# A change to a kernel

A Trainium2 kernel in raw Bass. Each change is traced through the code before it is run; then its result is given, and at the end why.

## The inputs

From the reference program:

~~~python
D_MODEL = 1024
BATCH = 1
SEQ = 2048
DEPTH = 1
CHUNK = 64
EXPAND = 2
D_MIX = EXPAND * D_MODEL
D_ATTN = D_MIX // 2
D_RET = D_MIX - D_ATTN
ATT_HEAD_DIM = 64
ATT_HEADS = D_ATTN // ATT_HEAD_DIM
ATT_KV_HEADS = 4
ATT_GROUP = ATT_HEADS // ATT_KV_HEADS
WINDOW = 128
WINDOW_CHUNKS = WINDOW // CHUNK
RET_HEADS = 8
RET_V_DIM = D_RET // RET_HEADS
RET_QK_DIM = RET_V_DIM // 2
EPS = 1e-6
SPLIT_SIZES = (
    D_ATTN,
    ATT_KV_HEADS * ATT_HEAD_DIM,
    ATT_KV_HEADS * ATT_HEAD_DIM,
    D_ATTN,
    RET_HEADS * RET_QK_DIM,
    RET_HEADS * RET_QK_DIM,
    D_RET,
    D_RET,
)
D_IN_PROJ = sum(SPLIT_SIZES)
SPLIT_POINTS = tuple(sum(SPLIT_SIZES[:i + 1]) for i in range(len(SPLIT_SIZES) - 1))
kernel_name = "hybrid_swa_retention_block"
_drawn_inputs = setup_inputs
def setup_inputs(seed: int = 0) -> dict:
    key = jax.random.key(seed)
    ks = jax.random.split(key, 8)
    f32 = jnp.float32
    x = jax.random.normal(ks[0], (BATCH, SEQ, D_MODEL), f32)
    norm_gain = 1.0 + 0.02 * jax.random.normal(ks[1], (D_MODEL,), f32)
    w_in = jax.random.normal(ks[2], (D_MODEL, D_IN_PROJ), f32) * D_MODEL ** -0.5
    q_norm_gain = 1.0 + 0.02 * jax.random.normal(ks[3], (ATT_HEAD_DIM,), f32)
    k_norm_gain = 1.0 + 0.02 * jax.random.normal(ks[4], (ATT_HEAD_DIM,), f32)
    sink_logits = 0.5 * jax.random.normal(ks[5], (ATT_HEADS,), f32)
    ret_norm_gain = 1.0 + 0.02 * jax.random.normal(ks[6], (D_RET,), f32)
    w_out = jax.random.normal(ks[7], (D_MIX, D_MODEL), f32) * D_MIX ** -0.5
    return {"x": x, "norm_gain": norm_gain, "w_in": w_in, "q_norm_gain": q_norm_gain,
            "k_norm_gain": k_norm_gain, "sink_logits": sink_logits,
            "ret_norm_gain": ret_norm_gain, "w_out": w_out}
def setup_inputs(seed=0):
    import zlib
    import numpy as np
    out = dict(_drawn_inputs(seed))
    spreads = {}
    factors = {'norm_gain': 3.077,
     'q_norm_gain': 8.0,
     'k_norm_gain': 8.0,
     'sink_logits': 8.0,
     'ret_norm_gain': 7.063}
    for name, (base, spread) in spreads.items():
        noise = np.random.default_rng([zlib.crc32(name.encode()), seed]).standard_normal(out[name].shape)
        drawn = base * np.exp(spread * noise) if base else spread * noise
        out[name] = __import__('jax').numpy.asarray(drawn.astype(out[name].dtype))
    for name, factor in factors.items():
        out[name] = (out[name] * factor).astype(out[name].dtype)
    return out
~~~

## The kernel

This version passes the check below. Parts that the changes do not touch are left out, as marked.

~~~python
from contextlib import ExitStack
import concourse.bass as bass
from concourse import mybir
F32 = mybir.dt.float32
F32R = mybir.dt.float32r
ALU = mybir.AluOpType
ACT = mybir.ActivationFunctionType
AX = mybir.AxisListType
P = 128
SEQ, DM = 2048, 1024
CHUNK = 64
HD = 64
HEADS, KVH = 16, 4
RET_HEADS, RV = 8, 128
EPS = 1e-6
BLK = 512
NB = SEQ // BLK
NT = BLK // P
KT = DM // P
NU = KVH
C_AQ, C_AK, C_AV, C_AG, C_RQ, C_RK, C_RV, C_RG = 0, 1024, 1280, 1536, 2560, 3072, 3584, 4608
D_ATTN = 1024
J_QKV, J_AG, J_RQ, J_RK, J_RVG, J_OUT, JOBS = 0, 4, 6, 7, 8, 12, 20
# ... lines 24 to 26 left out
W_DMAS = [3, 3, 2, 1]
STEPS = {
    3: [("TQ", 0)], 4: [("TQ", 1)], 5: [("TQ", 2), ("S", 0)], 6: [("TQ", 3), ("S", 1)],
    7: [("PT", 0), ("S", 2)], 8: [("PT", 1), ("PV", 0), ("S", 3)],
# ... lines 31 to 39 stand in the diff
def build(nc, x, norm_gain, w_in, q_gain, k_gain, sinks, ret_gain, w_out, c_bias0, c_bias, c_ret, c_ident, out):
    w_in_v = w_in.rearrange("(k p) n -> p k n", p=P)
    w_out_v = w_out.rearrange("(k p) n -> p k n", p=P)
    sinks_v = sinks.rearrange("(h a) -> a h", a=2)
    with ExitStack() as ctx:
        def sb(name, shape, dt=F32):
            return ctx.enter_context(nc.sbuf_tensor(name, shape, dt))
        def pb(name):
            return ctx.enter_context(nc.psum_tensor(name, [P, 512], F32))
        def sem(name):
            return ctx.enter_context(nc.semaphore(name))
# ... lines 51 to 57 stand in the diff
        sx = sb("sx", [P, 2 * BLK])
        xbuf = [gate, sx]
        th = sb("th", [P, BLK])
        raw = sb("raw", [P, 2, 384])
        qn = sb("qn", [P, 2, 384])
        qS = sb("qS", [P, NT, 4, P], F32R)
        kHH, kLL = sb("kHH", [P, CHUNK + BLK], F32R), sb("kLL", [P, CHUNK + BLK], F32R)
        voH, voL = sb("voH", [P, NT, HD], F32R), sb("voL", [P, NT, HD], F32R)
        veH, veL = sb("veH", [P, NT, HD], F32R), sb("veL", [P, NT, HD], F32R)
        kcar = sb("kcar", [P, NU, 2, CHUNK], F32R)
# ... lines 68 to 70 left out
        bias = sb("bias", [P, 768])
        sink, nsink = sb("sink", [P, 2]), sb("nsink", [P, 2])
        m4, nm4, d4, den, es, rc = (sb(n_, [P, 4]) for n_ in ("m4", "nm4", "d4", "den", "es", "rc"))
        ss, ms, rstd = sb("ss", [P, 5]), sb("ms", [P, 5]), sb("rstd", [P, 5])
        mhalf = sb("mhalf", [P, 8])
        rqH, rqL = sb("rqH", [P, 2, BLK], F32R), sb("rqL", [P, 2, BLK], F32R)
        rkH, rkL = sb("rkH", [P, BLK], F32R), sb("rkL", [P, BLK], F32R)
        kr = sb("kr", [P, BLK])
# ... lines 79 to 86 left out
        cret = sb("cret", [P, 513])
        cD, cwq, cwk, cg = cret[:, 0:256], cret[:, 256:384], cret[:, 384:512], cret[:, 512:513]
        gain = sb("gain", [P, 2 * RV])
        ident = sb("ident", [P, P])
        ngain = sb("ngain", [P, KT])
        qkg = sb("qkg", [P, 2])
# ... lines 93 to 107 stand in the diff
            for dst, src in ((ident[:, :], c_ident), (ngain[:, :], norm_gain.rearrange("(k p) -> p k", p=P))):
                sp.dma_start(dst, src, allow_slow_non_contiguous=True).then_inc(S["s_ident"], 16)
            for half in range(2):
# ... lines 111 to 163 stand in the diff
            pool.sem_inc(S["s_wl"], CREDIT_WL)
            pool.wait_ge(S["s_mhalf"], 1)
            def wl(n, p, subs):
# ... lines 167 to 194 stand in the diff
            def wh(n, p, subs):
                for s in subs:
                    c = s // 2
                    if s == subs[0]:
# ... lines 199 to 208 stand in the diff
                    act.wait_ge(S["s_qn"], nth(n, 4, t - 2))
                act.activation(raw[:, t % 2], jb[t % 2][:, 0:384], ACT.Copy).then_inc(S["s_raw"], 1)
                act.wait_ge(S["s_raw"], nth(n, 4, t))
                if t >= 1:
                    act.wait_ge(S["s_ms"], nth(n, 4, t - 1))
                act.activation(th[:, 0:320], raw[:, t % 2, 0:320], ACT.Square).then_inc(S["s_sq"], 1)
                act.activation(voH[:, t], raw[:, t % 2, 320:384], ACT.Copy).then_inc(S["s_voh"], 1)
            def tqh(n, t):
                act.wait_ge(S["s_tq"], nth(n, 4, t))
# ... lines 218 to 221 left out
                act.activation(kHH[:, CHUNK + t * P:CHUNK + (t + 1) * P], tr[:, 256:384], ACT.Copy,
                               scale=qkg[:, 1:2]).then_inc(S["s_tqh"], 1)
            def ag(n, i):
                act.wait_ge(S["s_job"], nth(n, JOBS, J_AG + i) + CREDIT_JOB)
                if i == 0:
                    act.wait_ge(S["s_ms"], nth(n, 4, 3))
                else:
                    act.wait_ge(S["s_gate"], nth(n, 2, 0))
                act.activation(th[:, :], jb[i % 2][:, :], ACT.Tanh, scale=0.5).then_inc(S["s_agt"], 1)
            def exps(n, t):
                act.wait_ge(S["s_nm"], nth(n, 4, t))
                for i in range(4):
                    v = sx[:, (t % 2) * 512 + i * P:(t % 2) * 512 + (i + 1) * P]
                    act.activation(v, v, ACT.Exp, bias=nm4[:, i:i + 1], accum_out=den[:, i:i + 1])
                act.activation(es[:, :], d4[:, :], ACT.Exp).then_inc(S["s_exp"], 1)
            def pth(n, t):
                act.wait_ge(S["s_pt"], nth(n, 4, t))
                if t >= 1:
                    act.wait_ge(S["s_pv"], nth(n, 4, t - 1))
                act.activation(pTH[:, :], ptb[:, :], ACT.Copy).then_inc(S["s_pth"], 1)
            def rqh(n):
                act.wait_ge(S["s_qpr"], nth(n, 1, 0))
                for a in range(2):
                    rows = slice(a * 64, a * 64 + 64)
                    i = act.activation(rqH[rows, a], th[rows, :], ACT.Copy)
                i.then_inc(S["s_rqh"], 1)
            def rk(n):
                act.wait_ge(S["s_job"], nth(n, JOBS, J_RK) + CREDIT_JOB)
                act.activation(kr[:, :], jb[1][:, :], ACT.Copy)
                act.activation(rkH[:, :], jb[1][:, :], ACT.Copy).then_inc(S["s_rkh"], 1)
            def rvg(n, t):
# ... lines 253 to 261 left out
            def mixh(n, t):
                act.wait_ge(S["s_mixr"], nth(n, 4, t))
                act.activation(mxH[:, 0:2, t * P:(t + 1) * P], mixr[:, :, :], ACT.Copy).then_inc(S["s_mixh"], 1)
            def kwh_ah(n, t):
                act.wait_ge(S["s_kw"], nth(n, 4, t))
                if t >= 1:
                    act.wait_ge(S["s_i"], nth(n, 4, t - 1))
                act.activation(kwH[:, :], kwr[:, :], ACT.Copy).then_inc(S["s_kwh"], 1)
                act.wait_ge(S["s_am"], nth(n, 4, t))
                act.activation(aH[:, :], amr[:, :], ACT.Copy).then_inc(S["s_ah"], 1)
            def rh(n, t):
                if t == 0:
                    act.wait_ge(S["s_rcur"], nth(n, 1, 0))
                else:
                    act.wait_ge(S["s_rupd"], nth(n, 4, t - 1) + CREDIT_UPD)
                act.activation(rH[:, :], rcur[:, :], ACT.Copy).then_inc(S["s_rh"], 1)
            def ocopy(n, t):
                act.wait_ge(S["s_rupd"], nth(n, 4, t) + CREDIT_UPD)
                if t >= 1:
                    act.wait_ge(S["s_mr"], nth(n, 4, t - 1))
                act.activation(oraw[:, :, :], ro[:, 0:256].rearrange("p (h e) -> p h e", h=2), ACT.Copy
                               ).then_inc(S["s_oc"], 1)
            def mth(n, t):
# ... lines 285 to 335 stand in the diff
            v.memset(rqH[:, :, :].bitcast(F32), 0.0).then_inc(S["s_zero"], 1)
            v.memset(rqL[:, :, :].bitcast(F32), 0.0).then_inc(S["s_zero"], 1)
            v.memset(kcar[:, :, :, :].bitcast(F32), 0.0).then_inc(S["s_zero"], 1)
            v.memset(vcar[:, :, :, :].bitcast(F32), 0.0).then_inc(S["s_zero"], 1)
# ... lines 340 to 345 stand in the diff
            def carry_in(n, u):
                v.wait_ge(S["s_carry"], n + 1)
                v.wait_ge(S["s_rupd"], 4 * n + CREDIT_UPD)
                v.wait_ge(S["s_cattn"], 64 * n + 64)
                v.tensor_scalar(nsink[:, :], sink[:, :], -1.0, None, ALU.mult).then_inc(S["s_nsink"], 1)
                v.tensor_copy(kHH[:, 0:CHUNK], kcar[:, bass.ds(u, 1), 0].rearrange("p o c -> p (o c)").bitcast(F32))
                v.tensor_copy(kLL[:, 0:CHUNK], kcar[:, bass.ds(u, 1), 1].rearrange("p o c -> p (o c)").bitcast(F32))
# ... lines 353 to 355 left out
                v.tensor_copy(rcur[:, :], rst[:, bass.ds(u, 1)].rearrange("p o c -> p (o c)")).then_inc(S["s_rcur"], 1)
            def qkv(n, u, t):
                v.wait_ge(S["s_sq"], nth(n, 4, t))
                link(v.tensor_reduce(ss[:, :], th[:, 0:320].rearrange("p (h d) -> p h d", d=HD), AX.X, ALU.add))
                v.tensor_scalar(ms[:, :], ss[:, :], 1.0 / HD, EPS, ALU.mult, ALU.add).then_inc(S["s_ms"], 1)
                v.wait_ge(S["s_voh"], nth(n, 4, t))
# ... lines 362 to 377 left out
            def tql(n, t):
# ... lines 379 to 385 left out
                cols = slice(CHUNK + t * P, CHUNK + (t + 1) * P)
# ... lines 387 to 389 left out
            def part1(n, t):
# ... lines 391 to 413 left out
            def agg(n, i):
                v.wait_ge(S["s_agt"], nth(n, 2, i))
                v.scalar_tensor_tensor(out=gate[:, i * 512:(i + 1) * 512], in0=th[:, :], scalar=1.0, in1=jb[i % 2][:, :],
                                       op0=ALU.add, op1=ALU.mult).then_inc(S["s_gate"], 1)
            def ptl(n, t):
                v.wait_ge(S["s_pth"], nth(n, 4, t))
                sub(pTL[:, :], ptb[:, :], pTH[:, :]).then_inc(S["s_ptl"], 1)
# ... lines 421 to 433 left out
            def mixl(n, t):
                v.wait_ge(S["s_mixh"], nth(n, 4, t))
                sub(mxL[:, 0:2, t * P:(t + 1) * P], mixr[:, :, :], mxH[:, 0:2, t * P:(t + 1) * P]
                    ).then_inc(S["s_mixl"], 1)
            def rq_decay(n):
                v.wait_ge(S["s_job"], nth(n, JOBS, J_RQ) + CREDIT_JOB)
                v.wait_ge(S["s_cret"], 32 * n + 32)
                v.tensor_tensor(th[:, :].rearrange("p (t i) -> p t i", i=P),
                                jb[0][:, :].rearrange("p (t i) -> p t i", i=P),
                                cwq.unsqueeze(1).broadcast_to([P, NT, P]), ALU.mult).then_inc(S["s_qpr"], 1)
            def rql(n):
                v.wait_ge(S["s_rqh"], nth(n, 1, 0))
                for a in range(2):
                    rows = slice(a * 64, a * 64 + 64)
                    i = sub(rqL[rows, a], th[rows, :], rqH[rows, a])
                i.then_inc(S["s_rql"], 1)
            def rkl(n):
                v.wait_ge(S["s_rkh"], nth(n, 1, 0))
                sub(rkL[:, :], jb[1][:, :], rkH[:, :]).then_inc(S["s_rkl"], 1)
            def rvg(n, t):
                v.wait_ge(S["s_rvt"], nth(n, 4, t))
                bank, g = jb[t % 2], gg[:, t % 2]
# ... lines 456 to 458 left out
                v.scalar_tensor_tensor(out=g, in0=th[:, 0:256], scalar=1.0, in1=bank[:, 256:512], op0=ALU.add,
                                       op1=ALU.mult).then_inc(S["s_rvg"], 1)
            def kw_am(n, t):
# ... lines 462 to 465 left out
                v.tensor_tensor(kwr[:, :], tr[:, 0:128], cwk, ALU.mult).then_inc(S["s_kw"], 1)
                v.wait_ge(S["s_a"], nth(n, 4, t))
                v.tensor_tensor(amr[:, :], ab[:, 0:256], cD, ALU.mult).then_inc(S["s_am"], 1)
            def kwl_al(n, t):
                v.wait_ge(S["s_kwh"], nth(n, 4, t))
                sub(kwL[:, :], kwr[:, :], kwH[:, :]).then_inc(S["s_kwl"], 1)
                v.wait_ge(S["s_ah"], nth(n, 4, t))
                sub(aL[:, :], amr[:, :], aH[:, :]).then_inc(S["s_al"], 1)
            def rl(n, t):
                v.wait_ge(S["s_rh"], nth(n, 4, t))
                sub(rL[:, :], rcur[:, :], rH[:, :]).then_inc(S["s_rl"], 1)
            def rupd(n, t, u=None):
                v.wait_ge(S["s_i"], nth(n, 4, t))
                for a in range(2):
                    rows = slice(a * 64, a * 64 + 64)
                    new = rcur[rows, :] if t < NT - 1 else rst[rows, bass.ds(u, 1)].rearrange("p o c -> p (o c)")
# ... lines 482 to 488 stand in the diff
                link(i)
                v.scalar_tensor_tensor(out=gg[:, t % 2], in0=gg[:, t % 2], scalar=0.5, in1=gain[:, :], op0=ALU.mult,
                                       op1=ALU.mult)
                for h in range(2):
# ... lines 493 to 498 stand in the diff
                link(i)
                if t >= 1:
                    v.wait_ge(S["s_mt"], nth(n, 4, t - 1))
                v.tensor_tensor(mr[:, :, :], oraw[:, :, :], gg[:, t % 2].rearrange("p (h e) -> p h e", h=2), ALU.mult
                                ).then_inc(S["s_mr"], 1)
            def mtl(n, t):
                v.wait_ge(S["s_mth"], nth(n, 4, t))
                sub(mxL[:, 2:4, t * P:(t + 1) * P], tr[:, 0:256].rearrange("p (h q) -> p h q", h=2),
                    mxH[:, 2:4, t * P:(t + 1) * P]).then_inc(S["s_mtl"], 1)
            def add(n, b, i):
                v.wait_ge(S["s_job"], nth(n, JOBS, J_OUT + i) + CREDIT_JOB)
                if i == 0:
                    v.wait_ge(S["s_accin"], 16 * b + 16)
# ... lines 512 to 563 stand in the diff
            pe.wait_ge(S["s_ident"], 96)
            def mm3(o, pairs):
                last = len(pairs) - 1
# ... lines 567 to 571 left out
            def bank_free(n, j):
                if j < 2:
                    pe.wait_ge(S["s_acc"], n * 8 + (6 + j + 1))
                elif j < 6:
                    pe.wait_ge(S["s_raw"], nth(n, 4, j - 2))
                elif j < 8:
                    pe.wait_ge(S["s_gate"], nth(n, 2, j - 6))
                elif j == 8:
                    pe.wait_ge(S["s_qpr"], nth(n, 1, 0))
                elif j == 9:
                    pe.wait_ge(S["s_rkl"], nth(n, 1, 0))
                elif j < 14:
                    pe.wait_ge(S["s_rvg"], nth(n, 4, j - 10))
                else:
# ... lines 586 to 593 stand in the diff
                    pairs = []
                    for k in range(KT):
                        if j < J_AG or j >= J_RVG:
                            t = j if j < J_AG else j - J_RVG
                            cols = slice(t * P, (t + 1) * P)
# ... lines 599 to 605 left out
                    first = j in (J_QKV, J_AG, J_RVG)
                else:
# ... lines 608 to 612 left out
                    cols = slice(t * P, (t + 1) * P)
# ... lines 614 to 616 left out
                    first = t == 0
# ... lines 618 to 661 left out
            def PV(n, t):
# ... lines 663 to 665 left out
                for pos in range(2):
# ... lines 667 to 669 left out
                    cols = slice(pos * 256, pos * 256 + 256)
# ... lines 671 to 683 left out
            def A(n, t):
# ... lines 685 to 689 left out
                cols = slice(t * P, (t + 1) * P)
# ... lines 691 to 693 left out
            def I(n, t):
# ... lines 695 to 700 left out
                cols = slice(t * P, (t + 1) * P)
# ... lines 702 to 707 left out
            def MT(n, t):
# ... lines 709 to 711 left out
                else:
                    pe.wait_ge(S["s_mtl"], nth(n, 4, t - 1))
                for h in range(2):
# ... lines 715 to 737 stand in the diff
    import concourse.bacc as bacc
    from concourse.bass_utils import run_bass_kernel_spmd as run
    f32 = np.float32
    slopes = (2.0 ** (-8.0 * (np.arange(HEADS) + 1.0) / HEADS)).astype(f32)
    q = np.arange(CHUNK)[:, None]
    ki = np.arange(2 * CHUNK)[None, :]
    dist = np.abs(q + CHUNK - ki).astype(f32)
    even = np.concatenate([dist[:, CHUNK:], dist[:, :CHUNK]], axis=1)
    c_bias = np.zeros((KVH, P, 512), f32)
    c_bias0 = np.zeros((NB, KVH, P, 256), f32)
# ... lines 748 to 756 left out
    c_ret = np.zeros((NU, P, 513), f32)
    i = np.arange(P)
    scale = HD ** -0.5
    for h in range(RET_HEADS):
        u, a = h // 2, h % 2
        g = 1.0 - 2.0 ** (-5.0 - h)
        di = g ** np.abs(i[None, :] - i[:, None]) * (i[:, None] // CHUNK <= i[None, :] // CHUNK)
        c_ret[u, :, a * P:(a + 1) * P] = scale * di * g ** (-(i[None, :] + 1.0))
        rows = slice(64 * a, 64 * a + 64)
# ... lines 766 to 772 stand in the diff
    args = [nc.dram_tensor(n, a.shape, F32, kind="ExternalInput").ap() for n, a in arrays.items()]
    out = nc.dram_tensor("out_dram", _OUT_SHAPE, F32, kind="ExternalOutput").ap()
    build(nc, *args, out)
    r = run(nc, [arrays], core_ids=[0])
    return r.results[0]["out_dram"]
~~~

## The check

Each version is built for the chip and then run in the instruction-level simulator with its race detector on. The run must end, and the outputs must be finite and agree with the reference within bounds. A version can fail by a data race, a semaphore race, a deadlock, NaN or inf, wrong values, a read of memory that it has not written, or a refusal by the build. The simulator fills memory that was never written with NaN and refuses most reads of bytes that still belong to an earlier tile. The race detector takes semaphore waits and drains, with what follows from them, as order. Queue order serves between TensorE's matmuls and transposes, except in the row-tile case below; on another engine it does not order a compute instruction's write after an earlier compute instruction's read, whatever the distance. It also counts as data races, when nothing orders them, two engines on one PSUM bank and 32-partition quadrant, reads included; two matmuls from different row tiles of one tiling mode into one bank and quadrant; and two Pool instructions in which different Q7 cores both read or both write the same 16 partitions, the cores being counted from each operand's start partition. A wait on an engine's compute instruction covers its earlier compute instructions. Most reads of SBUF or PSUM bytes last written under another tensor's name are refused, padding included.

## Change 1, to the kernel above

~~~diff
--- before.py
+++ after.py
@@ -31,9 +31,11 @@
     9: [("PT", 2), ("PV", 1), ("KT", 0), ("A", 0)],
     10: [("PT", 3), ("PV", 2), ("I", 0), ("KT", 1), ("A", 1)],
     11: [("PV", 3), ("I", 1), ("KT", 2), ("A", 2), ("MT", 0)],
-    12: [("I", 2), ("KT", 3), ("A", 3), ("MT", 1)],
-    14: [("I", 3), ("MT", 2)], 16: [("MT", 3)],
+    12: [("I", 2), ("KT", 3), ("A", 3)],
+    13: [("I", 3), ("MT", 1)], 15: [("MT", 2)], 17: [("MT", 3)],
 }
+X_STEPS = {15: 0, 16: 1, 18: 2, 20: 3}
+STAGES = 4
 CREDIT_JOB, CREDIT_ACC, CREDIT_SAVE, CREDIT_UPD, CREDIT_WL = JOBS, 2 * NT, 1, NT, 32
 def nth(n, per_unit, j):
     return n * per_unit + (j + 1)
@@ -51,7 +53,7 @@
         hTH, hTL = sb("hTH", [P, KT, BLK], F32R), sb("hTL", [P, KT, BLK], F32R)
         wH = [sb(f"wH{i}", [P, W_SUBS, 512], F32R) for i in range(2)]
         wL = [sb(f"wL{i}", [P, W_SUBS, 512], F32R) for i in range(2)]
-        stage = sb("stage", [P, 2, 2, 512])
+        stage = sb("stage", [P, STAGES, 2, 512])
         acc = sb("acc", [P, NT, DM])
         mxH, mxL = sb("mxH", [P, 4, BLK], F32R), sb("mxL", [P, 4, BLK], F32R)
         gate = sb("gate", [P, 2 * BLK])
@@ -93,15 +95,16 @@
         xss, xms, xr = sb("xss", [P, 2]), sb("xms", [P, 2]), sb("xr", [P, 1])
         jb = [pb("jb0"), pb("jb1")]
         tr, sbk, ptb, ob, ab, ro = pb("tr"), pb("sbk"), pb("ptb"), pb("ob"), pb("ab"), pb("ro")
-        names = """s_ident s_mhalf s_zero s_x0 s_x1 s_xsq s_xss s_xms s_xr s_xn s_xT s_xH s_xL s_accin s_store
-            s_w0 s_w1 s_wh s_wl s_job s_cattn s_cret s_raw s_sq s_voh s_ms s_rstd s_qn s_tq s_tqh s_tql
+        names = """s_ident s_mhalf s_zero s_x0 s_x1 s_xsq s_xms s_xr s_xn s_xT s_xH s_xL s_accin s_store
+            s_w0 s_w1 s_w2 s_w3 s_wh s_wl s_job s_cattn s_cret s_raw s_sq s_voh s_ms s_rstd s_qn s_tq s_tqh s_tql
             s_s s_x s_nm s_exp s_pn s_pt s_pth s_ptl s_pv s_mixr s_mixh s_mixl s_agt s_gate
             s_qpr s_rqh s_rql s_rkh s_rkl s_rvt s_rvg s_kt s_kw s_kwh s_kwl s_a s_am s_ah s_al
             s_i s_rupd s_oc s_rh s_rl s_rcur s_var s_grs s_mr s_mt s_mth s_mtl s_acc s_nsink s_carin s_carry
             s_dve s_dvex""".split()
         S = {name: sem(name) for name in names}
         s_x = [S["s_x0"], S["s_x1"]]
-        s_w = [S["s_w0"], S["s_w1"]]
+        s_w = [S["s_w0"], S["s_w1"], S["s_w2"], S["s_w3"]]
+        xbanks = ((sbk, ptb), (ob, ab))
         block = ctx.enter_context(nc.Block())
         @block.sync
         def _(sp):
@@ -111,53 +114,72 @@
                 rows = slice(half * HD, half * HD + HD)
                 sp.dma_start(qkg[rows, 0:1], q_gain.rearrange("(d o) -> d o", o=1)).then_inc(S["s_ident"], 16)
                 sp.dma_start(qkg[rows, 1:2], k_gain.rearrange("(d o) -> d o", o=1)).then_inc(S["s_ident"], 16)
-            def stage_dma(n, u, p, c):
-                i = 4 * p + c
-                sp.wait_ge(S["s_wl"], nth(n, 32, 2 * (i - 2) + 1) + CREDIT_WL)
-                q = s_w[c % 2]
-                dst = stage[:, c % 2]
-                if p == 0:
-                    for at, w, col in ((0, 256, C_AQ), (256, 64, C_AK), (320, 64, C_AV)):
-                        sp.dma_start(dst[:, :, at:at + w],
-                                     w_in_v[:, 2 * c:2 * c + 2, bass.ds(u * w + col, w)]).then_inc(q, 16)
-                elif p == 1:
-                    for at, w, col in ((0, 256, C_AG), (256, 128, C_RQ), (384, 128, C_RK)):
-                        sp.dma_start(dst[:, :, at:at + w],
-                                     w_in_v[:, 2 * c:2 * c + 2, bass.ds(u * w + col, w)]).then_inc(q, 16)
-                elif p == 2:
-                    for at, w, col in ((0, 256, C_RV), (256, 256, C_RG)):
-                        sp.dma_start(dst[:, :, at:at + w],
-                                     w_in_v[:, 2 * c:2 * c + 2, bass.ds(u * w + col, w)]).then_inc(q, 16)
-                else:
-                    base = (c % 2) * KT
-                    sp.dma_start(dst[:, :, :],
-                                 w_out_v[:, bass.ds(u * 2 + base, 2), (c // 2) * 512:(c // 2 + 1) * 512]).then_inc(q, 16)
-            with sp.Fori(0, NB) as b:
-                sp.wait_ge(S["s_carry"], 4 * b + 1)
-                for t in range(NT):
-                    if t >= 2:
-                        sp.wait_ge(S["s_xT"], nth(b, 8, 2 * (t - 2) + 1))
-                    sp.dma_start(xbuf[t % 2][:, :], x[0, bass.ds(b * BLK + t * P, P), :]).then_inc(s_x[t % 2], 16)
-                sp.wait_ge(S["s_store"], 16 * b + 16)
-                sp.dma_start(acc[:, :, :], x[0, bass.ds(b * BLK, BLK), :].rearrange("(t p) d -> p t d", p=P)
-                             ).then_inc(S["s_accin"], 16)
-                with sp.Fori(0, NU) as u:
-                    n = b * NU + u
-                    for c in range(4):
-                        stage_dma(n, u, 0, c)
-                    sp.wait_ge(S["s_carry"], n + 1)
-                    sp.dma_start(bias[:, 0:256], c_bias0[b, u]).then_inc(S["s_cattn"], 16)
-                    sp.dma_start(bias[:, 256:768], c_bias[u]).then_inc(S["s_cattn"], 16)
-                    for a in range(2):
-                        sp.dma_start(sink[a * 64:a * 64 + 64, :],
-                                     sinks_v[a, bass.ds(u * 2, 2)].partition_broadcast(64),
-                                     allow_slow_non_contiguous=True).then_inc(S["s_cattn"], 16)
-                    sp.wait_ge(S["s_rupd"], 4 * n + CREDIT_UPD)
-                    sp.dma_start(cret[:, :], c_ret[u]).then_inc(S["s_cret"], 16)
-                    sp.dma_start(gain[:, :], ret_gain[bass.ds(u * 256, 256)].partition_broadcast(P)).then_inc(S["s_cret"], 16)
-                    for p in range(1, 4):
-                        for c in range(4):
-                            stage_dma(n, u, p, c)
+            def panel(n, u, p):
+                for c in range(4):
+                    sp.wait_ge(S["s_wl"], nth(n, 32, 8 * (p - 1) + 2 * c + 1) + CREDIT_WL)
+                    dst, done = stage[:, c], s_w[c]
+                    if p < 3:
+                        strips = (((0, 256, C_AQ), (256, 64, C_AK), (320, 64, C_AV)),
+                                  ((0, 256, C_AG), (256, 128, C_RQ), (384, 128, C_RK)),
+                                  ((0, 256, C_RV), (256, 256, C_RG)))[p]
+                        for at, w, col in strips:
+                            sp.dma_start(dst[:, :, at:at + w],
+                                         w_in_v[:, 2 * c:2 * c + 2, bass.ds(u * w + col, w)]).then_inc(done, 16)
+                    else:
+                        base = (c % 2) * KT
+                        sp.dma_start(dst[:, :, :], w_out_v[:, bass.ds(u * 2 + base, 2),
+                                                           (c // 2) * 512:(c // 2 + 1) * 512]).then_inc(done, 16)
+            def x_tile(b, t):
+                if t < 2:
+                    sp.wait_ge(S["s_carry"], NU * b + 1)
+                else:
+                    sp.wait_ge(S["s_xT"], nth(b, 4, t - 2))
+                sp.dma_start(xbuf[t % 2][:, :], x[0, bass.ds(b * BLK + t * P, P), :]).then_inc(s_x[t % 2], 16)
+            def rest(b, u, first=False):
+                n = b * NU + u
+                sp.wait_ge(S["s_carry"], n + 1)
+                sp.dma_start(bias[:, 0:256], c_bias0[b, u]).then_inc(S["s_cattn"], 16)
+                sp.dma_start(bias[:, 256:768], c_bias[u]).then_inc(S["s_cattn"], 16)
+                for a in range(2):
+                    sp.dma_start(sink[a * 64:a * 64 + 64, :],
+                                 sinks_v[a, bass.ds(u * 2, 2)].partition_broadcast(64),
+                                 allow_slow_non_contiguous=True).then_inc(S["s_cattn"], 16)
+                sp.wait_ge(S["s_var"], 4 * n + CREDIT_UPD)
+                sp.dma_start(cret[:, :], c_ret[u]).then_inc(S["s_cret"], 16)
+                sp.dma_start(gain[:, :], ret_gain[bass.ds(u * 256, 256)].partition_broadcast(P)).then_inc(S["s_cret"], 16)
+                panel(n, u, 1)
+                if first:
+                    sp.wait_ge(S["s_store"], 16 * b + 16)
+                    sp.dma_start(acc[:, :, :], x[0, bass.ds(b * BLK, BLK), :].rearrange("(t p) d -> p t d", p=P)
+                                 ).then_inc(S["s_accin"], 16)
+                panel(n, u, 2)
+                panel(n, u, 3)
+            def store(b):
+                sp.wait_ge(S["s_acc"], b * 32 + (32 + CREDIT_ACC))
+                sp.dma_start(out[0, bass.ds(b * BLK, BLK), :].rearrange("(t p) d -> p t d", p=P), acc[:, :, :]
+                             ).then_inc(S["s_store"], 16)
+            def units(b):
+                rest(b, 0, first=True)
+                panel(b * NU + 1, 1, 0)
+                with sp.Fori(1, NU - 1) as u:
+                    rest(b, u)
+                    panel(b * NU + u + 1, u + 1, 0)
+                rest(b, NU - 1)
+            for t in range(NT):
+                if t == 2:
+                    panel(0, 0, 0)
+                x_tile(0, t)
+            with sp.Fori(0, NB - 1) as b:
+                units(b)
+                x_tile(b + 1, 0)
+                x_tile(b + 1, 1)
+                panel((b + 1) * NU, 0, 0)
+                x_tile(b + 1, 2)
+                x_tile(b + 1, 3)
+                store(b)
+            units(NB - 1)
+            store(NB - 1)
+            sp.wait_ge(S["s_store"], 16 * (NB + 1))
         @block.gpsimd
         def _(pool):
             pool.memset(mhalf[:, :], -0.5).then_inc(S["s_mhalf"], 1)
@@ -167,28 +189,44 @@
                 for s in subs:
                     pool.wait_ge(S["s_wh"], nth(n, 32, 8 * p + s))
                     w = W_WIDTH[p]
-                    pool.tensor_tensor(wL[p % 2][:, s, 0:w], stage[:, (s // 2) % 2, s % 2, 0:w],
+                    pool.tensor_tensor(wL[p % 2][:, s, 0:w], stage[:, s // 2, s % 2, 0:w],
                                        wH[p % 2][:, s, 0:w].bitcast(F32), ALU.subtract).then_inc(S["s_wl"], 1)
             def rpow(n, t):
                 pool.wait_ge(S["s_ms"], nth(n, 4, t))
                 pool.tensor_tensor(rstd[:, :], ms[:, :], mhalf[:, 0:5], ALU.pow).then_inc(S["s_rstd"], 1)
             def gpow(n, t):
-                pool.wait_ge(S["s_var"], nth(n, 4, t))
+                pool.wait_ge(S["s_var"], nth(n, 4, t) + CREDIT_UPD)
                 pool.tensor_tensor(grs[:, :], ve[:, :], mhalf[:, 0:2], ALU.pow).then_inc(S["s_grs"], 1)
-            with pool.Fori(0, NB) as b:
+            def xpow(b, t):
+                pool.wait_ge(S["s_xms"], nth(b, 4, t))
+                pool.tensor_tensor(xr[:, :], xms[:, 1:2], mhalf[:, 0:1], ALU.pow).then_inc(S["s_xr"], 1)
+            def unit(b, u, nxt, x_next):
+                n = b * NU + u
+                rpow(n, 0); wl(n, 1, (0, 1, 2))
+                rpow(n, 1); wl(n, 1, (3, 4, 5))
+                rpow(n, 2); wl(n, 1, (6, 7))
+                rpow(n, 3); wl(n, 2, range(8))
+                wl(n, 3, range(0, 6))
+                gpow(n, 0); wl(n, 3, (6, 7))
+                gpow(n, 1); gpow(n, 2)
+                if nxt:
+                    wl(n + 1, 0, (0, 1))
+                gpow(n, 3)
                 for t in range(NT):
-                    pool.wait_ge(S["s_xms"], nth(b, 4, t))
-                    pool.tensor_tensor(xr[:, :], xms[:, 1:2], mhalf[:, 0:1], ALU.pow).then_inc(S["s_xr"], 1)
-                with pool.Fori(0, NU) as u:
-                    n = b * NU + u
-                    wl(n, 0, range(8))
-                    rpow(n, 0); wl(n, 1, (0, 1, 2))
-                    rpow(n, 1); wl(n, 1, (3, 4, 5))
-                    rpow(n, 2); wl(n, 1, (6, 7))
-                    rpow(n, 3); wl(n, 2, range(8))
-                    wl(n, 3, range(0, 6))
-                    gpow(n, 0); wl(n, 3, (6, 7))
-                    gpow(n, 1); gpow(n, 2); gpow(n, 3)
+                    if x_next:
+                        xpow(b + 1, t)
+                    if nxt and t < 3:
+                        wl(n + 1, 0, (2 * t + 2, 2 * t + 3))
+            for t in range(NT):
+                xpow(0, t)
+                wl(0, 0, (2 * t, 2 * t + 1))
+            with pool.Fori(0, NB - 1) as b:
+                with pool.Fori(0, NU - 1) as u:
+                    unit(b, u, True, False)
+                unit(b, NU - 1, True, True)
+            with pool.Fori(0, NU - 1) as u:
+                unit(NB - 1, u, True, False)
+            unit(NB - 1, NU - 1, False, False)
         @block.scalar
         def _(act):
             act.wait_ge(S["s_ident"], 96)
@@ -199,10 +237,10 @@
                         last = {0: J_OUT - 1 - JOBS, 1: JOBS - 1 - JOBS, 2: J_AG - 1, 3: J_RK}[p]
                         act.wait_ge(S["s_job"], nth(n, JOBS, last) + CREDIT_JOB)
                     if s % 2 == 0 or s == subs[0]:
-                        done = sum(2 * W_DMAS[q] for q in range(p)) + (c // 2 + 1) * W_DMAS[p]
-                        act.wait_ge(s_w[c % 2], n * (16 * 18) + 16 * done)
+                        done = sum(W_DMAS[:p + 1])
+                        act.wait_ge(s_w[c], n * (16 * sum(W_DMAS)) + 16 * done)
                     w = W_WIDTH[p]
-                    act.activation(wH[p % 2][:, s, 0:w], stage[:, c % 2, s % 2, 0:w], ACT.Copy).then_inc(S["s_wh"], 1)
+                    act.activation(wH[p % 2][:, s, 0:w], stage[:, c, s % 2, 0:w], ACT.Copy).then_inc(S["s_wh"], 1)
             def qkv(n, t):
                 act.wait_ge(S["s_job"], nth(n, JOBS, J_QKV + t) + CREDIT_JOB)
                 if t >= 2:
@@ -285,51 +323,71 @@
                 act.wait_ge(S["s_mt"], nth(n, 4, t))
                 act.activation(mxH[:, 2:4, t * P:(t + 1) * P], tr[:, 0:256].rearrange("p (h q) -> p h q", h=2),
                                ACT.Copy).then_inc(S["s_mth"], 1)
-            with act.Fori(0, NB) as b:
-                for t in range(NT):
-                    act.wait_ge(s_x[t % 2], b * 32 + 16 * (t // 2 + 1))
-                    if t >= 1:
-                        act.wait_ge(S["s_xms"], nth(b, 4, t - 1))
-                    for h in range(2):
-                        i = act.activation((th, kr)[h][:, :], xbuf[t % 2][:, h * 512:(h + 1) * 512], ACT.Square,
-                                           accum_out=xss[:, h:h + 1])
-                    i.then_inc(S["s_xsq"], 1)
-                    for h in range(2):
-                        act.wait_ge(S["s_xT"], nth(b, 8, 2 * t + h))
-                        bank = (sbk, ptb)[h]
-                        for k in range(4):
-                            i = act.activation(hTH[:, 4 * h + k, t * P:(t + 1) * P], bank[:, k * P:(k + 1) * P],
-                                               ACT.Copy, scale=ngain[:, 4 * h + k:4 * h + k + 1])
-                        i.then_inc(S["s_xH"], 1)
-                with act.Fori(0, NU) as u:
-                    n = b * NU + u
-                    wh(n, 0, list(range(8)))
-                    qkv(n, 0); wh(n, 1, [0, 1, 2])
-                    qkv(n, 1); wh(n, 1, [3, 4, 5])
-                    qkv(n, 2); tqh(n, 0); wh(n, 1, [6, 7])
-                    qkv(n, 3); tqh(n, 1); wh(n, 2, [0, 1])
-                    tqh(n, 2); ag(n, 0); wh(n, 2, [2, 3]); exps(n, 0)
-                    tqh(n, 3); ag(n, 1); wh(n, 2, [4, 5]); exps(n, 1)
-                    pth(n, 0); rqh(n); wh(n, 2, [6, 7]); exps(n, 2)
-                    pth(n, 1); rk(n); mixh(n, 0); wh(n, 3, [0, 1]); exps(n, 3); rh(n, 0)
-                    pth(n, 2); rvg(n, 0); mixh(n, 1); kwh_ah(n, 0); wh(n, 3, [2, 3])
-                    pth(n, 3); rvg(n, 1); mixh(n, 2); ocopy(n, 0); rh(n, 1); kwh_ah(n, 1); wh(n, 3, [4, 5])
-                    rvg(n, 2); mixh(n, 3); ocopy(n, 1); rh(n, 2); kwh_ah(n, 2); wh(n, 3, [6, 7]); mth(n, 0)
-                    rvg(n, 3); ocopy(n, 2); rh(n, 3); kwh_ah(n, 3); mth(n, 1)
-                    ocopy(n, 3); mth(n, 2)
-                    mth(n, 3)
-                act.wait_ge(S["s_acc"], b * 32 + (32 + CREDIT_ACC))
-                act.dma_start(out[0, bass.ds(b * BLK, BLK), :].rearrange("(t p) d -> p t d", p=P), acc[:, :, :]
-                              ).then_inc(S["s_store"], 16)
-            act.wait_ge(S["s_store"], 16 * (NB + 1))
+            def xsq(b, t):
+                act.wait_ge(s_x[t % 2], b * 32 + 16 * (t // 2 + 1))
+                if t >= 1:
+                    act.wait_ge(S["s_xms"], nth(b, 4, t - 1))
+                for h in range(2):
+                    i = act.activation((th, kr)[h][:, :], xbuf[t % 2][:, h * 512:(h + 1) * 512], ACT.Square,
+                                       accum_out=xss[:, h:h + 1])
+                i.then_inc(S["s_xsq"], 1)
+            def xh(b, t):
+                act.wait_ge(S["s_xT"], nth(b, 4, t))
+                for h in range(2):
+                    for k in range(4):
+                        i = act.activation(hTH[:, 4 * h + k, t * P:(t + 1) * P], xbanks[t % 2][h][:, k * P:(k + 1) * P],
+                                           ACT.Copy, scale=ngain[:, 4 * h + k:4 * h + k + 1])
+                    i.then_inc(S["s_xH"], 1)
+            def unit(b, u, nxt, x_next):
+                n = b * NU + u
+                w = lambda *subs: wh(n + 1, 0, list(subs)) if nxt else None
+                qkv(n, 0); wh(n, 1, [0, 1, 2])
+                qkv(n, 1); wh(n, 1, [3, 4, 5])
+                tqh(n, 0); qkv(n, 2); wh(n, 1, [6, 7])
+                tqh(n, 1); qkv(n, 3); wh(n, 2, [0, 1])
+                tqh(n, 2); ag(n, 0); wh(n, 2, [2, 3]); exps(n, 0)
+                tqh(n, 3); ag(n, 1); wh(n, 2, [4, 5]); exps(n, 1)
+                pth(n, 0); rqh(n); wh(n, 2, [6, 7]); exps(n, 2)
+                pth(n, 1); rk(n); mixh(n, 0); wh(n, 3, [0, 1]); exps(n, 3); rh(n, 0)
+                pth(n, 2); rvg(n, 0); mixh(n, 1); kwh_ah(n, 0); wh(n, 3, [2, 3])
+                pth(n, 3); rvg(n, 1); mixh(n, 2); ocopy(n, 0); rh(n, 1); kwh_ah(n, 1); wh(n, 3, [4, 5])
+                rvg(n, 2); mixh(n, 3); ocopy(n, 1); rh(n, 2); kwh_ah(n, 2); mth(n, 0); wh(n, 3, [6, 7])
+                rvg(n, 3); ocopy(n, 2); rh(n, 3); kwh_ah(n, 3); w(0, 1)
+                if x_next:
+                    xsq(b + 1, 0)
+                mth(n, 1); ocopy(n, 3)
+                if x_next:
+                    xsq(b + 1, 1)
+                w(2, 3); mth(n, 2)
+                if x_next:
+                    xh(b + 1, 0); xsq(b + 1, 2); xh(b + 1, 1)
+                w(4, 5); mth(n, 3)
+                if x_next:
+                    xsq(b + 1, 3); xh(b + 1, 2)
+                w(6, 7)
+                if x_next:
+                    xh(b + 1, 3)
+            for t in range(NT):
+                xsq(0, t)
+                if t >= 1:
+                    xh(0, t - 1)
+                wh(0, 0, [2 * t, 2 * t + 1])
+            xh(0, NT - 1)
+            with act.Fori(0, NB - 1) as b:
+                with act.Fori(0, NU - 1) as u:
+                    unit(b, u, True, False)
+                unit(b, NU - 1, True, True)
+            with act.Fori(0, NU - 1) as u:
+                unit(NB - 1, u, True, False)
+            unit(NB - 1, NU - 1, False, False)
         @block.vector
         def _(v):
-            UNIT_LINKS, X_LINKS = 36, NT
-            link_at = {"s_dve": [0, 0], "s_dvex": [0, 0]}
-            def link(ins, name="s_dve"):
-                ins.then_inc(S[name], 1)
-                link_at[name][0] += 1
-                v.wait_ge(S[name], link_at[name][1] + link_at[name][0])
+            UNIT_LINKS = 36
+            link_at = [0, 0]
+            def link(ins):
+                ins.then_inc(S["s_dve"], 1)
+                link_at[0] += 1
+                v.wait_ge(S["s_dve"], link_at[1] + link_at[0])
             def sub(out, a, h):
                 return v.tensor_tensor(out, a, h.bitcast(F32), ALU.subtract)
             v.memset(rst[:, :, :], 0.0).then_inc(S["s_zero"], 1)
@@ -340,6 +398,7 @@
             v.sem_inc(S["s_acc"], CREDIT_ACC)
             v.sem_inc(S["s_carry"], CREDIT_SAVE)
             v.sem_inc(S["s_rupd"], CREDIT_UPD)
+            v.sem_inc(S["s_var"], CREDIT_UPD)
             v.sem_inc(S["s_store"], 16)
             v.wait_ge(S["s_zero"], 5)
             v.wait_ge(S["s_ident"], 96)
@@ -482,7 +541,7 @@
                     i = v.scalar_tensor_tensor(out=new, in0=rcur[rows, :], scalar=cg[rows, :],
                                                in1=ro[rows, 256 + a * P:256 + (a + 1) * P], op0=ALU.mult, op1=ALU.add)
                 i.then_inc(S["s_rupd"], 1)
-            def gn(n, t):
+            def gna(n, t):
                 v.wait_ge(S["s_oc"], nth(n, 4, t))
                 for h in range(2):
                     i = v.bn_stats(st[:, h], oraw[:, h])
@@ -493,6 +552,7 @@
                     i = v.bn_aggr(mv[:, h], st[:, h])
                 link(i)
                 v.tensor_scalar(ve[:, :], mv[:, :, 1], EPS, None, ALU.add).then_inc(S["s_var"], 1)
+            def gnb(n, t):
                 v.wait_ge(S["s_grs"], nth(n, 4, t))
                 for h in range(2):
                     i = v.tensor_scalar(oraw[:, h], oraw[:, h], mv[:, h, 0:1], grs[:, h:h + 1], ALU.subtract, ALU.mult)
@@ -512,52 +572,66 @@
                 v.wait_ge(S["s_acc"], n * 8 + (i + 1))
                 a = acc[:, i // 2, (i % 2) * 512:(i % 2 + 1) * 512]
                 v.tensor_tensor(a, a, jb[i % 2][:, :], ALU.add).then_inc(S["s_acc"], 1)
-            with v.Fori(0, NB) as b:
-                link_at["s_dvex"] = [0, b * X_LINKS]
-                for t in range(NT):
-                    v.wait_ge(S["s_xsq"], nth(b, 4, t))
-                    link(v.tensor_tensor(xms[:, 0:1], xss[:, 0:1], xss[:, 1:2], ALU.add), "s_dvex")
-                    v.tensor_scalar(xms[:, 1:2], xms[:, 0:1], 1.0 / DM, EPS, ALU.mult, ALU.add).then_inc(S["s_xms"], 1)
-                    v.wait_ge(S["s_xr"], nth(b, 4, t))
-                    v.tensor_scalar(xbuf[t % 2][:, :], xbuf[t % 2][:, :], xr[:, 0:1], None, ALU.mult
-                                    ).then_inc(S["s_xn"], 1)
-                    for h in range(2):
-                        v.wait_ge(S["s_xH"], nth(b, 8, 2 * t + h))
-                        bank = (sbk, ptb)[h]
-                        for k in range(4):
-                            kk, cols = 4 * h + k, slice(t * P, (t + 1) * P)
-                            i = v.scalar_tensor_tensor(out=hTL[:, kk, cols], in0=bank[:, k * P:(k + 1) * P],
-                                                       scalar=ngain[:, kk:kk + 1], in1=hTH[:, kk, cols].bitcast(F32),
-                                                       op0=ALU.mult, op1=ALU.subtract)
-                        i.then_inc(S["s_xL"], 1)
-                with v.Fori(0, NU) as u:
-                    n = b * NU + u
-                    link_at["s_dve"] = [0, n * UNIT_LINKS]
-                    carry_in(n, u)
-                    qkv(n, u, 0)
-                    qkv(n, u, 1)
-                    qkv(n, u, 2); tql(n, 0)
-                    qkv(n, u, 3); tql(n, 1)
-                    tql(n, 2); part1(n, 0); agg(n, 0); part2(n, 0)
-                    tql(n, 3); part1(n, 1); agg(n, 1); part2(n, 1)
-                    ptl(n, 0); rq_decay(n); part1(n, 2); rql(n); part2(n, 2)
-                    ptl(n, 1); part1(n, 3); rkl(n); mix(n, 0); mixl(n, 0); part2(n, 3); rl(n, 0)
-                    ptl(n, 2); rvg(n, 0); mix(n, 1); kw_am(n, 0); mixl(n, 1); kwl_al(n, 0)
-                    ptl(n, 3); rvg(n, 1); mix(n, 2); rupd(n, 0); kw_am(n, 1); mixl(n, 2); rl(n, 1); kwl_al(n, 1)
-                    gn(n, 0)
-                    rvg(n, 2); mix(n, 3); rupd(n, 1); kw_am(n, 2); mixl(n, 3); rl(n, 2); kwl_al(n, 2); gn(n, 1)
-                    mtl(n, 0)
-                    rvg(n, 3); rupd(n, 2); kw_am(n, 3); rl(n, 3); kwl_al(n, 3); gn(n, 2); mtl(n, 1)
-                    v.tensor_copy(kcar[:, bass.ds(u, 1), 0].rearrange("p o c -> p (o c)"), kHH[:, BLK:BLK + CHUNK].bitcast(F32))
-                    v.tensor_copy(kcar[:, bass.ds(u, 1), 1].rearrange("p o c -> p (o c)"), kLL[:, BLK:BLK + CHUNK].bitcast(F32)
-                                  ).then_inc(S["s_carry"], 1)
-                    add(n, b, 0)
-                    add(n, b, 1); rupd(n, 3, u)
-                    add(n, b, 2); gn(n, 3); mtl(n, 2)
-                    add(n, b, 3); mtl(n, 3)
-                    for i in range(4, 8):
-                        add(n, b, i)
-                    assert link_at["s_dve"][0] == UNIT_LINKS, link_at
+            def xn(b, t):
+                v.wait_ge(S["s_xsq"], nth(b, 4, t))
+                v.tensor_tensor(xms[:, 0:1], xss[:, 0:1], xss[:, 1:2], ALU.add).then_inc(S["s_dvex"], 1)
+                v.wait_ge(S["s_dvex"], nth(b, 4, t))
+                v.tensor_scalar(xms[:, 1:2], xms[:, 0:1], 1.0 / DM, EPS, ALU.mult, ALU.add).then_inc(S["s_xms"], 1)
+                v.wait_ge(S["s_xr"], nth(b, 4, t))
+                v.tensor_scalar(xbuf[t % 2][:, :], xbuf[t % 2][:, :], xr[:, 0:1], None, ALU.mult
+                                ).then_inc(S["s_xn"], 1)
+            def xl(b, t):
+                for h in range(2):
+                    v.wait_ge(S["s_xH"], nth(b, 8, 2 * t + h))
+                    for k in range(4):
+                        kk, cols = 4 * h + k, slice(t * P, (t + 1) * P)
+                        i = v.scalar_tensor_tensor(out=hTL[:, kk, cols], in0=xbanks[t % 2][h][:, k * P:(k + 1) * P],
+                                                   scalar=ngain[:, kk:kk + 1], in1=hTH[:, kk, cols].bitcast(F32),
+                                                   op0=ALU.mult, op1=ALU.subtract)
+                i.then_inc(S["s_xL"], 1)
+            def unit(b, u, x_next):
+                n = b * NU + u
+                link_at[:] = [0, n * UNIT_LINKS]
+                x = lambda f, t: f(b + 1, t) if x_next else None
+                carry_in(n, u)
+                qkv(n, u, 0)
+                qkv(n, u, 1)
+                tql(n, 0); qkv(n, u, 2)
+                tql(n, 1); qkv(n, u, 3)
+                tql(n, 2); part1(n, 0); agg(n, 0); part2(n, 0)
+                tql(n, 3); part1(n, 1); agg(n, 1); part2(n, 1)
+                ptl(n, 0); rq_decay(n); part1(n, 2); rql(n); part2(n, 2)
+                ptl(n, 1); part1(n, 3); rkl(n); mix(n, 0); mixl(n, 0); part2(n, 3); rl(n, 0)
+                ptl(n, 2); rvg(n, 0); mix(n, 1); kw_am(n, 0); mixl(n, 1); kwl_al(n, 0)
+                ptl(n, 3); rvg(n, 1); mix(n, 2); rupd(n, 0); kw_am(n, 1); gna(n, 0); mixl(n, 2); rl(n, 1)
+                kwl_al(n, 1); gnb(n, 0)
+                rvg(n, 2); mix(n, 3); rupd(n, 1); kw_am(n, 2); gna(n, 1); mixl(n, 3); rl(n, 2); kwl_al(n, 2)
+                mtl(n, 0); gnb(n, 1)
+                rvg(n, 3); rupd(n, 2); kw_am(n, 3); gna(n, 2); rl(n, 3); kwl_al(n, 3)
+                v.tensor_copy(kcar[:, bass.ds(u, 1), 0].rearrange("p o c -> p (o c)"), kHH[:, BLK:BLK + CHUNK].bitcast(F32))
+                v.tensor_copy(kcar[:, bass.ds(u, 1), 1].rearrange("p o c -> p (o c)"), kLL[:, BLK:BLK + CHUNK].bitcast(F32)
+                              ).then_inc(S["s_carry"], 1)
+                add(n, b, 0); mtl(n, 1); gnb(n, 2); rupd(n, 3, u); gna(n, 3); x(xn, 0)
+                add(n, b, 1); x(xn, 1)
+                add(n, b, 2); mtl(n, 2); gnb(n, 3); x(xl, 0)
+                add(n, b, 3); x(xl, 1); x(xn, 2)
+                add(n, b, 4); mtl(n, 3)
+                add(n, b, 5); x(xn, 3); x(xl, 2)
+                add(n, b, 6)
+                add(n, b, 7); x(xl, 3)
+                assert link_at[0] == UNIT_LINKS, link_at
+            for t in range(NT):
+                xn(0, t)
+                if t >= 1:
+                    xl(0, t - 1)
+            xl(0, NT - 1)
+            with v.Fori(0, NB - 1) as b:
+                with v.Fori(0, NU - 1) as u:
+                    unit(b, u, False)
+                unit(b, NU - 1, True)
+            with v.Fori(0, NU - 1) as u:
+                unit(NB - 1, u, False)
+            unit(NB - 1, NU - 1, False)
         @block.tensor
         def _(pe):
             pe.sem_inc(S["s_job"], CREDIT_JOB)
@@ -586,8 +660,8 @@
                     pe.wait_ge(S["s_acc"], nth(n, 8, j - 14) + CREDIT_ACC)
             def job(n, b, j):
                 bank_free(n, j)
-                if j == 0:
-                    pe.wait_ge(S["s_xL"], 8 * b + 8)
+                if j < J_AG:
+                    pe.wait_ge(S["s_xL"], nth(b, 4, j))
                 if j < J_OUT:
                     p = 0 if j < J_AG else 1 if j < J_RVG else 2
                     W, L = wH[p % 2], wL[p % 2]
@@ -715,23 +789,32 @@
                     m = pe.transpose(tr[:, h * P:(h + 1) * P], mr[:, h], ident[:, :])
                 m.then_inc(S["s_mt"], 1)
             steps = {"TQ": TQ, "S": S_, "PT": PT, "PV": PV, "KT": KT_, "A": A, "I": I, "MT": MT}
-            with pe.Fori(0, NB) as b:
-                for t in range(NT):
-                    pe.wait_ge(S["s_xn"], nth(b, 4, t))
-                    for h in range(2):
-                        if t >= 1:
-                            pe.wait_ge(S["s_xL"], nth(b, 8, 2 * (t - 1) + h))
-                        bank = (sbk, ptb)[h]
-                        for k in range(4):
-                            kk = 4 * h + k
-                            m = pe.transpose(bank[:, k * P:(k + 1) * P], xbuf[t % 2][:, kk * P:(kk + 1) * P], ident[:, :])
-                        m.then_inc(S["s_xT"], 1)
-                with pe.Fori(0, NU) as u:
-                    n = b * NU + u
-                    for j in range(JOBS):
-                        for what, t in STEPS.get(j, ()):
-                            steps[what](n, t)
+            def XT(b, t):
+                pe.wait_ge(S["s_xn"], nth(b, 4, t))
+                if t >= 2:
+                    pe.wait_ge(S["s_xL"], nth(b, 4, t - 2))
+                for k in range(KT):
+                    m = pe.transpose(xbanks[t % 2][k // 4][:, (k % 4) * P:(k % 4 + 1) * P],
+                                     xbuf[t % 2][:, k * P:(k + 1) * P], ident[:, :])
+                m.then_inc(S["s_xT"], 1)
+            def unit(b, u, x_next):
+                n = b * NU + u
+                for j in range(JOBS + 1):
+                    for what, t in STEPS.get(j, ()):
+                        steps[what](n, t)
+                    if x_next and j in X_STEPS:
+                        XT(b + 1, X_STEPS[j])
+                    if j < JOBS:
                         job(n, b, j)
+            for t in range(NT):
+                XT(0, t)
+            with pe.Fori(0, NB - 1) as b:
+                with pe.Fori(0, NU - 1) as u:
+                    unit(b, u, False)
+                unit(b, NU - 1, True)
+            with pe.Fori(0, NU - 1) as u:
+                unit(NB - 1, u, False)
+            unit(NB - 1, NU - 1, False)
 _OUT_SHAPE = (1, SEQ, DM)
 def kernel(**inputs):
     import numpy as np
@@ -766,7 +849,7 @@
         c_ret[u, rows, 256:384] = g ** (i[None, :] + 1.0)
         c_ret[u, :, 384 + 64 * a:384 + 64 * a + 64] = (scale * g ** (127.0 - i))[:, None]
         c_ret[u, rows, 512] = g ** 128.0
-    nc = bacc.Bacc("TRN2", target_bir_lowering=False, num_devices=1, dynamic_dma_scratch_size=8192)
+    nc = bacc.Bacc("TRN2", target_bir_lowering=False, num_devices=1, dynamic_dma_scratch_size=1024)
     names = ("x", "norm_gain", "w_in", "q_norm_gain", "k_norm_gain", "sink_logits", "ret_norm_gain", "w_out")
     arrays = {f"{n}_dram": np.ascontiguousarray(inputs[n]) for n in names}
     arrays.update(c_bias0_dram=c_bias0, c_bias_dram=c_bias, c_ret_dram=c_ret, c_ident_dram=np.eye(P, dtype=f32))
~~~

### Trace

1. The diff, hunk by hunk.
- Tables: `MT` 1 moves from job slot 12 to 13, `I` 3 to 13, `MT` 2 and 3 to 15 and 17. `X_STEPS` and `STAGES = 4` are new.
- `stage` has four slots. `s_xss` goes, `s_w2 s_w3` come, and `xbanks` is (sbk, ptb), (ob, ab).
- SP: `panel`, `x_tile`, `rest`, `store`, with panel 0 of the next unit prefetched. The gain/cret guard moves from `s_rupd` to `s_var`.
- Pool, ACT, VectorE, PE: x work of block b+1 goes inside the last unit of block b. `gn` splits into `gna` and `gnb`. `s_xT` and `s_xL` count 4 per block, `s_xH` stays at 8.
- Scratch falls from 8192 to 1024.

2. Stage slots. `sp.wait_ge(S["s_wl"], nth(n, 32, 8 * (p - 1) + 2 * c + 1) + CREDIT_WL)`. For n=0, p=0, c=3 this is 32, equal to the credit. For n=1, p=0, c=0 it is 32-8+1+1+32=58, and the count after unit 0, panel 3, sub 1 is 32+24+2=58. Pool's `s_wl` follows `s_wh`, so ACT's read of the slot is covered too. Slot c receives 3+3+2+1=9 DMAs per unit; ACT waits `n * (16 * sum(W_DMAS)) + 16 * done`, giving 48, 96, 128, 144, then 192. Each wait needs every DMA so far on that semaphore, and the next panel's DMAs start only after the slot was read. No partial count can satisfy it.

3. Weight buffers. Does early `wh(n + 1, 0, ...)` overwrite wH[0] while panel 2 is in use? `last` is 11-20=-9, so the target is 20(n+1)-8+20, job 11 of unit n. Jobs 8 to 11 are the last readers of wH[0]; later jobs use wH[1]. Pool's wL[0] write follows `s_wh`. Closed.

4. Input buffers gate and sx. For block b+1, `x_tile` 0 and 1 wait `s_carry` ≥ 4b+5, which is credit 1 plus unit 4b+3's carry. VectorE has issued `mix(n,3)`, `part2(n,3)` and `rvg(n,3)` before it; mix 3 follows PV 3, which follows PT's read of sx on PE. Tiles 2 and 3 wait `s_xT` of tile t-2, after the in-place scaling (`s_xn`) and PE's read. In the next block, agg's write of gate comes through `s_agt` from job 4, itself after XT 3.

5. Scratch th and kr in `xsq(b + 1, 0)`: last readers are VectorE `rvg(n,3)` and PE KT 3. The wait on `s_x0` implies SP saw the carry, which follows rvg 3 and kw_am 3 (after `s_kt`). xss is rewritten only after `s_xms` of t-1. xr is rewritten after `s_xms` of the next tile, later on VectorE than the scale that read xr. xms is rewritten after `s_xr`.

6. PSUM banks. XT 0 writes sbk and ptb after `s_xn`; that VectorE instruction follows part1(3) and ptl(3), and ptl waited for ACT's pth. XT 1 writes ob and ab after `s_xn` of tile 1, behind mix(3) and kw_am(3). XT 2 and 3 also wait `s_xL` of t-2. `xl` reads half h only after `s_xH` for that half, while ACT is by then in the other bank, so the two readers never share one. Before S 0 of the new block, job 3 waits `s_xL` = 4(b+1), covering all four tiles.

7. hTH/hTL. Could xh overwrite columns that jobs 8 to 11 still read? ACT waits `s_xT`, whose transpose PE issues at slot 15, after those jobs. The Trainium skill's TensorE page states that matmuls start and complete in program order. hTL is written after `s_xH`, so it inherits this.
Job j<4 waits `nth(b, 4, j)` and uses tile j; jobs 4 to 7 follow job 3's wait.

8. `s_var` as guard for gain and cret. If gain were read in `gnb`, 4n+4 would be too early. The gain multiply stands between the bn_stats link and bn_aggr, thus in `gna`, before `s_var`. rupd(n,3), which reads cg, precedes gna(n,3). gpow adds CREDIT_UPD. This order holds.

9. gna/gnb single buffers. VectorE order is gna0 gnb0 gna1 gnb1 gna2 gnb2 gna3 gnb3, so ve, mv, grs and oraw never hold two tiles. ocopy(t) waits `s_mr` of t-1, given by gnb(t-1). The write of gg by rvg(n,2) directly follows gnb(0)'s read of it; rvg's waits are partly left out, so nothing is concluded there. The old order had the same neighbours. The link count of 36 is unchanged, since the split moves links and x still uses `s_dvex`.

10. tr bank. KT 2, MT 0, KT 3, MT 1 keep their sequence. MT and KT waits are left out in part; the printed part shows `s_mtl` of t-1. TQ 0 of the next unit comes after job 1, whose `bank_free` needs add 7; mtl(n,3) now sits between add 4 and add 5, still earlier.

11. Deadlock, early unit. ACT now does tqh 0 before qkv 2. TQ 0 sits before job 3 and needs qn 0 from VectorE's qkv 0. Job 4 needs raw 2; TQ 1 is before job 4, so tqh 1 can follow. VectorE tql 0 follows qkv 1, whose rpow 1 follows wl(1; 0 to 2), supplied after qkv 0. No cycle.

12. Deadlock, last unit of a block.
- add 0 needs job 12. mtl 1 needs MT 1 (slot 13) and ACT mth 1, behind w(0,1) and xsq 0; these need the carry and SP's panel, nothing from add 0.
- gnb 2, rupd 3, gna 3, then xn 0: Pool reaches xpow 0 after gpow 3, freed by gna 3.
- xn 1 needs xpow 1 after wl(2,3); ACT's w(2,3) follows xsq 1, which needs only xms 0 and the tile.
- add 2 needs job 14 (mtl 1 done). mtl 2 needs MT 2 at 15. xl 0 needs XT 0 at 15. xl 1 needs XT 1 at 16, and ACT's xsq 2 before xh 1 needs tile 2, loaded after `s_xT` 0.
- xn 2 needs w(4,5), after xh 1. mtl 3 needs MT 3 at 17, after job 16 (add 2).
- xn 3 needs xpow 3, after wl(6,7), after ACT's xh 2, after XT 2 at 18; job 17 needs only add 3. Then XT 3 at 20 runs after job 19, which needs add 5.
Every wait points backward.

13. Prologue and accumulator. SP issues tiles 0 and 1, panel 0, tiles 2 and 3; ACT and Pool alternate the same way. XT 2 needs xl 0, issued after xn 1. `store(b)` waits 32b+40, credit 8 plus 32(b+1). Reloading acc waits `s_store` 16b+16; the final 80 is the credit plus four stores.

14. Space and operands. stage grows by 8192 B per partition and scratch shrinks by 7168, net 1024. Allocations are partly left out, so no total can be formed. No DMA is issued from Pool in the printed code, so the smaller SWDGE carveout has no visible user. Pool operands remain SBUF; xh and xl keep their operand kinds.

15. Weighing. No printed line yields a race, cycle or wrong count. The riskiest new access is XT 1 writing ob and ab inside a live unit; `pe.wait_ge(S["s_xn"], nth(b, 4, t))`, behind mix 3 and kw_am 3 on VectorE, closes it. What remains is the unseen space total and the left-out waits. The forecast is a pass.

Verdict before the run: it passes the check (chance of passing: 82 in 100).

### Result

The version passed the check.

## Why change 1 passed

A near version failed with a data race:

~~~text
RaceCondition: Single-core race (core 0)
READ(gain) without proper synchronization with prior op WRITE(gain) that updates s_cret to 64, but this READ only waited on s_cret >= 32. The prior op is SDMA packets on HWDGE queue of SP (qSPDynamicHW) engines 0,1,2,3,4,5,6,7,8,9,10,11,12,13,14,15 (#70 on engine 0).
Prior Instruction I-255 :  SP DMACopy out=[dt.float32@gain_set:[[256, 128], [1, 256]], R64[SP_bcreg0_lo:SP_bcreg0_hi]] in=[dt.float32@ret_norm_gain_dram_set:R[SP_tmp_253][[0, 128], [1, 256]], R64[SP_bcreg0_lo:SP_bcreg0_hi]] queue=qSPDynamicHW mode=Copy oob_is_err=True cce_op=AluOpType.bypass single_packet=False ant_dge_precooked=True  update:S[s_cret]+=16
[cut]
~~~

From that version to this one:

~~~diff
--- before.py
+++ after.py
@@ -145,5 +145,5 @@
                                  sinks_v[a, bass.ds(u * 2, 2)].partition_broadcast(64),
                                  allow_slow_non_contiguous=True).then_inc(S["s_cattn"], 16)
-                sp.wait_ge(S["s_rupd"], 4 * n + CREDIT_UPD)
+                sp.wait_ge(S["s_var"], 4 * n + CREDIT_UPD)
                 sp.dma_start(cret[:, :], c_ret[u]).then_inc(S["s_cret"], 16)
                 sp.dma_start(gain[:, :], ret_gain[bass.ds(u * 256, 256)].partition_broadcast(P)).then_inc(S["s_cret"], 16)
@@ -196,5 +196,5 @@
                 pool.tensor_tensor(rstd[:, :], ms[:, :], mhalf[:, 0:5], ALU.pow).then_inc(S["s_rstd"], 1)
             def gpow(n, t):
-                pool.wait_ge(S["s_var"], nth(n, 4, t))
+                pool.wait_ge(S["s_var"], nth(n, 4, t) + CREDIT_UPD)
                 pool.tensor_tensor(grs[:, :], ve[:, :], mhalf[:, 0:2], ALU.pow).then_inc(S["s_grs"], 1)
             def xpow(b, t):
@@ -399,4 +399,5 @@
             v.sem_inc(S["s_carry"], CREDIT_SAVE)
             v.sem_inc(S["s_rupd"], CREDIT_UPD)
+            v.sem_inc(S["s_var"], CREDIT_UPD)
             v.sem_inc(S["s_store"], 16)
             v.wait_ge(S["s_zero"], 5)
~~~

The riskiest place is the reload of `gain`. In `gna`, the in-place multiply of `gg` by `gain` precedes `bn_aggr`. The new VectorE row issues `rupd(n, 3, u); gna(n, 3)`, so the count of `s_rupd` is complete before `gain` has been read for tile 3.

The near version let SP reload after `sp.wait_ge(S["s_rupd"], 4 * n + CREDIT_UPD)`. Its message shows the DMA that brings `s_cret` to 64, which is unit 1's, against a read that had waited only for 32, which is unit 0's. The reader is not named; likely it is the multiply in `gna(0, 3)`.

The kernel before the change also waited on `s_rupd`. There, SP first staged panel 0 of the next unit, whose chunk 2 waited for that unit's first two `wl` results. Pool issued those after `gpow(n, 3)`, which waits on `s_var`. The prefetch removes that cover: panel 0 now waits only for the old unit's panel 3, and Pool issues `wl(n + 1, 0, (0, 1))` before `gpow(n, 3)`.

`sp.wait_ge(S["s_var"], 4 * n + CREDIT_UPD)` restores the order, because `s_var` is raised after the multiply; the credit of 4 is added on VectorE and in `gpow`. The deciding rule, an ordered write after an earlier read, comes from the check and the message.

The trace in hindsight. The forecast was right. Step 8 decided it: it places the gain multiply "in `gna`, before `s_var`", and the credit and unit count give 4n+4 as needed. Step 8 did not say why `s_rupd` had become too weak; the near run supplies that. Steps 4, 5, 9 and 10 rested partly on left-out lines (`mix`, `rvg`, `part2`, KT and MT waits), and step 14 on an unseen space total; the pass settles these doubts for the simulator and the build, not for the chip.

To carry over. When a prefetch is moved ahead of a reload in one queue, recheck which wait had ordered that reload after its last reader, since the removed wait may have done so through another engine. Guard the buffer with a semaphore raised after its own last read.
